# A change to a kernel

A Trainium2 kernel in raw Bass. Each change is traced through the code before it is run; then its result is given, and at the end why.

## The inputs

From the reference program:

~~~python
D_MODEL = 1024
BATCH = 1
SEQ = 512
DEPTH = 1
CHUNK = 64
PLE_DIM = 256
SB_HEADS = 8
SB_HEAD_DIM = 64
SB_WIDTH = SB_HEADS * SB_HEAD_DIM
SGU_GROUPS = 8
SGU_WIDTH = 512
SGU_GROUP_DIM = SGU_WIDTH // SGU_GROUPS
SGU_BLOCK = 128
QBLK = 128
N_EXPERTS = 32
TOP_K = 4
D_EXPERT = 1024
SWIGLU_ALPHA = 1.702
SWIGLU_LIMIT = 7.0
MOE_BLOCK = 128
EPS = 1e-6
SPLITS = (SB_WIDTH, SB_WIDTH, SB_WIDTH, SGU_WIDTH, SGU_WIDTH, D_MODEL, D_MODEL)
IN_COLS = sum(SPLITS)
kernel_name = 'hybrid_stickbreak_sgu_moe_block'
_drawn_inputs = setup_inputs
def setup_inputs(seed: int = 0) -> dict:
    key = jax.random.key(seed)
    ks = jax.random.split(key, 24)
    f32 = jnp.float32
    nrm = lambda k, shape, s: jax.random.normal(k, shape, f32) * s
    gain = lambda k, shape: 1.0 + 0.02 * jax.random.normal(k, shape, f32)
    return {
        'x': jax.random.normal(ks[0], (BATCH, SEQ, D_MODEL), f32),
        'p': jax.random.normal(ks[1], (DEPTH, BATCH, SEQ, PLE_DIM), f32),
        'g_mix': gain(ks[2], (DEPTH, D_MODEL)),
        'w_in': nrm(ks[3], (DEPTH, D_MODEL, IN_COLS), D_MODEL ** -0.5),
        'w_out_a': nrm(ks[4], (DEPTH, SB_WIDTH, D_MODEL), SB_WIDTH ** -0.5),
        'w_out_b': nrm(ks[5], (DEPTH, SGU_WIDTH, D_MODEL), SGU_WIDTH ** -0.5),
        'w_out': nrm(ks[6], (DEPTH, D_MODEL, D_MODEL), D_MODEL ** -0.5),
        'sgu_norm': gain(ks[7], (DEPTH, SGU_WIDTH)),
        'sgu_w': nrm(ks[8], (DEPTH, SGU_GROUPS, SGU_BLOCK, SGU_BLOCK), SGU_BLOCK ** -0.5),
        'sgu_b': 1.0 + 0.02 * jax.random.normal(ks[9], (DEPTH, SGU_GROUPS, SGU_BLOCK), f32),
        'g_moe': gain(ks[10], (DEPTH, D_MODEL)),
        'w_router': nrm(ks[11], (DEPTH, D_MODEL, N_EXPERTS), D_MODEL ** -0.5),
        'b_router': nrm(ks[12], (DEPTH, N_EXPERTS), 0.01),
        'w1': nrm(ks[13], (DEPTH, N_EXPERTS, D_MODEL, 2 * D_EXPERT), D_MODEL ** -0.5),
        'b1': nrm(ks[14], (DEPTH, N_EXPERTS, 2 * D_EXPERT), 0.02),
        'w2': nrm(ks[15], (DEPTH, N_EXPERTS, D_EXPERT, D_MODEL), D_EXPERT ** -0.5),
        'b2': nrm(ks[16], (DEPTH, N_EXPERTS, D_MODEL), 0.02),
        'g_ple': gain(ks[17], (DEPTH, D_MODEL)),
        'w_ple_gate': nrm(ks[18], (DEPTH, D_MODEL, D_MODEL), D_MODEL ** -0.5),
        'w_ple_proj': nrm(ks[19], (DEPTH, PLE_DIM, D_MODEL), PLE_DIM ** -0.5),
        'g_final': gain(ks[20], (D_MODEL,)),
    }
def setup_inputs(seed=0):
    import zlib
    import numpy as np
    out = dict(_drawn_inputs(seed))
    spreads = {}
    factors = {'b1': 6.145, 'b2': 7.048, 'g_ple': 45.33, 'g_final': 8.691}
    for name, (base, spread) in spreads.items():
        noise = np.random.default_rng([zlib.crc32(name.encode()), seed]).standard_normal(out[name].shape)
        drawn = base * np.exp(spread * noise) if base else spread * noise
        out[name] = jnp.asarray(drawn.astype(out[name].dtype))
    for name, factor in factors.items():
        out[name] = (out[name] * factor).astype(out[name].dtype)
    return out
~~~

## The kernel

This version passes the check below. Parts that the changes do not touch are left out, as marked.

~~~python
from contextlib import ExitStack
import concourse.bass as bass
from concourse import mybir
ALU = mybir.AluOpType
ACT = mybir.ActivationFunctionType
F32 = mybir.dt.float32
BF16 = mybir.dt.bfloat16
I32 = mybir.dt.int32
U32 = mybir.dt.uint32
AX_X = mybir.AxisListType.X
P = 128
EPS = 1e-6
SWIGLU_ALPHA = 1.702
SWIGLU_LIMIT = 7.0
TOP_K = 4
SLOTS = 64
SGU_CHUNK = 64
def hybrid_block(nc, x, p, g_mix, w_in, w_out_a, w_out_b, w_out, sgu_norm, sgu_w, sgu_b, g_moe, w_router,
                 b_router, w1, b1, w2, b2, g_ple, w_ple_gate, w_ple_proj, g_final, out, dbg=None):
    T, D = x.shape[1], x.shape[2]
    NT = T // P
    KD = D // P
    WIDTH = w_out_a.shape[1]
    KW = WIDTH // P
    HD = 64
    HP = WIDTH // (2 * HD)
    GROUPS = sgu_w.shape[1]
    E = w_router.shape[2]
    DE = w2.shape[2]
    PLE = p.shape[3]
    KP = PLE // P
    MAX_BLOCKS = (E * (SLOTS - 1) + T * TOP_K) // SLOTS
    NG = MAX_BLOCKS + 1
    ROWS = T + SLOTS
    CH = KD * WIDTH
    assert CH == 4096 and D == 1024 and DE == 1024 and NT == 4 and E == 32
    with ExitStack() as ctx:
        def sb(name, shape, dt=F32):
            return ctx.enter_context(nc.sbuf_tensor(name, shape, dt))
        def sem(name):
            return ctx.enter_context(nc.semaphore(name))
        c_rows = nc.dram_tensor("c_rows", (T, D), F32).ap()
        acc_rows = nc.dram_tensor("acc_rows", (ROWS, D), F32).ap()
        pp_rows = nc.dram_tensor("pp_rows", (T, D), F32).ap()
        acc_halves = acc_rows.rearrange("r (h n) -> (r h) n", h=2)
        arena = sb("arena", [P, 11 * CH])
        def chunk(i, lo=0, n=CH):
            return arena[:, i * CH + lo:i * CH + lo + n]
# ... lines 49 to 66 left out
        ident = sb("ident", [P, P])
        tri = sb("tri", [P, P])
        neg1 = sb("neg1", [P, P])
# ... lines 70 to 72 left out
        xT = sb("xT", [P, KD, SLOTS])
        act_work = sb("act_work", [P, 3 * 512])
        glu, sig, lin = (act_work[:, 512 * i:512 * i + 512].rearrange("p (b n) -> p b n", b=2) for i in range(3))
        out_work = sb("out_work", [P, 2 * 512])
# ... lines 77 to 83 left out
        sgu_g_c = sb("sgu_g_c", [P, KW])
        sgu_b_bc = out_work[:, 0:512].rearrange("p (g t) -> p g t", g=GROUPS // 2)
        b_router_bc = sb("b_router_bc", [P, E])
        w_router_sb = sb("w_router_sb", [P, KD, E])
        small = sb("small", [P, 64])
        bn6 = sb("bn6", [P, NT, 6])
        bn2 = sb("bn2", [P, NT, 2])
        iota_i = sb("iota_i", [P, NG], I32)
        iota_f = sb("iota_f", [P, NG])
        tok1_f = sb("tok1_f", [P, NT])
        pad_c = sb("pad_c", [P, 2])
        pad_i = sb("pad_i", [P, 6], I32)
        tok_idx = sb("tok_idx", [P, NG], I32)
        dst_idx = sb("dst_idx", [P, NG], I32)
        gate_tab = sb("gate_tab", [P, NG])
        cum_i = sb("cum_i", [P, E + 1], I32)
        side_i = sb("side_i", [P, E + 1], I32)
        perm_i = sb("perm_i", [P, E + 1], I32)
        g_idx = sb("g_idx", [SLOTS, 1], I32)
        s_idx = sb("s_idx", [P, 1], I32)
        g_moe_bc = xg
        place_oh = out_work[:, :].rearrange("p (pos e) -> p pos e", e=E)
        place_v = act_work[:, 0:E * E].rearrange("p (pos e) -> p pos e", e=E)
        ATT = (NT + 3 + 2 + 1) * P
        att_e = [chunk(9, 0, ATT), chunk(9, ATT, ATT)]
        att_s = [chunk(9, 2 * ATT, ATT), act_work[:, 0:ATT]]
        cT = out_work[:, :].rearrange("p (k t) -> p k t", k=KD)
        route = chunk(9).rearrange("p (j n) -> p j n", j=NT * TOP_K)
        lg = sb("lg", [P, NT, E])
        top_v = sb("top_v", [P, NT, 8])
        top_i = sb("top_i", [P, NT, 8], U32)
        top_f = sb("top_f", [P, NT, 8])
        onehot = xT[:, :, :].rearrange("p k s -> p (k s)").rearrange("p (t k e) -> p t k e", t=NT, k=TOP_K)
        mask = sb("mask", [P, NT, E])
        mask_b = sb("mask_b", [P, NT, E], BF16)
        gates = sb("gates", [P, NT, TOP_K])
        gsum = sb("gsum", [P, NT])
        grec = sb("grec", [P, NT])
        nmax = sb("nmax", [P, NT])
        n_blk = sb("n_blk", [P, 2, E])
        cum_f = sb("cum_f", [P, E + 1])
        heavy = sb("heavy", [P, 6, E])
        n_heavy = sb("n_heavy", [P, 8])
        base64 = sb("base64", [P, E])
        zeros_e = sb("zeros_e", [P, E])
        posm = sb("posm", [P, NT, E])
        pos = sb("pos", [P, NT * TOP_K])
        pos_i = sb("pos_i", [P, 3, NT * TOP_K], I32)
        pos_f = lg[:, 0, 0:2 * NT * TOP_K].rearrange("p (a j) -> p a j", a=2)
        load_i = pos_i[:, :, :].rearrange("p a j -> p (a j)")[:, 0:E]
        tab_t = xT[:, 0:2, :]
        ps = ctx.enter_context(nc.psum_tensor("ps", [P, 8, 512], F32))
        s = {n: sem(n) for n in (
            "small_in", "g_bc_in", "wm_in", "bias_in", "x_again", "const_dve", "const_pool", "ident_ok",
            "sq_done", "rms_ok", "sqrt_done", "xn_ok", "xT_tr", "aT_act", "aT_dve", "wm_tr", "wmT_ok",
            "unit_done", "evac_act", "evac_dve", "z_done", "tri_done",
            "abs_ok", "ln_ok", "exp_ok", "sp_ok", "sp_masked", "w_ok", "w_masked",
            "ln_stats", "ln_std", "vs_ok", "ob_ok", "ob_tmp", "merged_ok", "oa_ok",
            "h_ok", "h_sq", "h_var", "h_std", "c_ok", "c_tr", "cT_ok", "logit_done", "c_written", "acc_done",
            "top_ok", "gexp_ok", "mask_ok", "rank_done", "route_ok", "table_done", "tables_ok",
            "dve_step", "act_step", "pool_step", "bias_ok",
            "tx_done", "xg_in", "xT_ok", "hA_done", "hB_done", "glu_ok", "sig_ok", "act_ok",
            "tA_done", "actT_ok", "mm2lo_done", "y_done", "y_ok", "y_free", "sel_ok", "moe_step", "tx_turn", "dma_turn", "load_turn",
            "p_in", "p_tr", "pT_ok", "pp_done", "pp_ok", "pp_written", "pp_in", "t_sq", "t_var", "t_std", "t_rec",
            "h_tr", "hT_act", "hT_dve",
            "pg_done", "pg_sig", "h2_ok", "f_sq", "f_var", "f_std", "out_ok", "out_written",
        )}
        w1_in = [sem(f"w1_in_{j}") for j in range(4)]
        w2lo_in = [sem(f"w2lo_in_{j}") for j in range(2)]
# ... lines 153 to 155 left out
        GROUP_BUF = {"q": 2, "k": 3, "v": 6, "vs": 7, "u": 2, "ga0": 3, "ga1": 6, "gb0": 7, "gb1": 2,
                     "woa": 3, "wob": 2, "wo0": 7, "wo1": 6}
        LOAD_ORDER = ["q", "k", "v", "vs", "u", "ga0", "ga1", "gb0", "gb1", "woa", "wo1", "wo0", "wob"]
        COLS = {"q": 0, "k": 1, "v": 2, "u": 3, "vs": 4, "ga0": 5, "ga1": 6, "gb0": 7, "gb1": 8}
# ... lines 160 to 162 left out
        PER = len(fill) // HP // 2
# ... lines 164 to 175 left out
        MIX_UNITS = len(units)
        units += [("wo", j) for j in range(2 * NT)]
        ON_ACT = ("q", "v", "vs", "u", "ga0", "ga1", "gb0", "gb1", "out")
# ... lines 179 to 184 left out
        def unit_bank(u):
            return ps[:, 6 + (unit_no[u] - 1) % 2, :]
# ... lines 187 to 196 left out
        def tr_bank(t):
            return 6 * (t % 2)
        def logit_ps(t):
            return ps[:, 3 if t == NT - 1 else 2, t * E:(t + 1) * E]
        def ring_wait(eng, g):
            eng.wait_ge(ring_in[GROUP_BUF[g]], ring_count[g])
        OFF = {0: 0, 1: 512, 3: 896, 2: 1024}
        w_in_v = w_in[0].rearrange("(k p) n -> p k n", p=P)
        def ring_view(g, k=KD):
            return chunk(GROUP_BUF[g]).rearrange("p (k n) -> p k n", k=k)
# ... lines 207 to 210 left out
        wproj = chunk(10, 0, 2048).rearrange("p (k n) -> p k n", k=KP)
        p_sb = chunk(10, 2048, 1024).rearrange("p (t c) -> p t c", t=NT)
        pT = chunk(10, 3072, 1024).rearrange("p (k t) -> p k t", k=KP)
# ... lines 214 to 225 left out
        def _(sp):
# ... lines 227 to 232 left out
            for j in range(GROUPS):
                sp.dma_start(sgu_b_bc[64 * (j % 2):64 * (j % 2) + 64, j // 2, :],
                             sgu_b[0, j:j + 1, :].to_broadcast([64, P])).then_inc(s["small_in"], 16)
            sp.dma_start(b_router_bc[:], b_router[0:1, :].to_broadcast([P, E])).then_inc(s["small_in"], 16)
            sp.dma_start(w_router_sb[:], w_router[0].rearrange("(k p) e -> p k e", p=P)).then_inc(s["small_in"], 16)
            sp.dma_start(wm_raw, sgu_w[0].rearrange("g t s -> t g s")).then_inc(s["wm_in"], 16)
# ... lines 239 to 251 left out
            for g in LOAD_ORDER[:4]:
                load_group(g)
            sp.dma_start(g_moe_bc[:], g_moe[0:1, :].to_broadcast([P, D])).then_inc(s["g_bc_in"], 16)
            for i in range(3):
                sp.dma_start(bias_f32[32 * i:32 * i + 32, 0:2 * DE], b1[0]).then_inc(s["bias_in"], 16)
# ... lines 257 to 263 left out
            sp.wait_ge(s["ob_ok"], GROUPS // 2)
            sp.dma_start(wproj, w_ple_proj[0].rearrange("(k p) n -> p k n", p=P)).then_inc(s["p_in"], 16)
            sp.dma_start(p_sb, p[0, 0].rearrange("(t p) d -> p t d", p=P)).then_inc(s["p_in"], 16)
            def arrival(j, n):
                if j < 8:
                    return w1_in[j % 4], 16 * (2 * n + j // 4 + 1)
                return (w2lo_in if j < 10 else w2hi_in)[j % 2], 16 * (n + 1)
            def load_piece(j, e, side):
                k = slice(2 * (j % 4), 2 * (j % 4) + 2)
                if j < 8:
                    dst = w1_buf[:, side, j // 4, k, :]
                    src = w1_v[:, e, k, DE * (j // 4):DE * (j // 4 + 1)]
                else:
                    h2 = slice(2 * (j % 2), 2 * (j % 2) + 2)
                    dst = w2lo_buf[:, side, h2, :] if j < 10 else w2hi_buf[:, h2, :]
                    src = w2_v[:, e, 2 * (j - 8):2 * (j - 8) + 2, :]
                sp.dma_start(dst, src).then_inc(arrival(j, 0)[0], 16)
            def load_first(js, e):
                for i, j in enumerate(js):
                    if i >= 3:
                        sp.wait_ge(*arrival(js[i - 3], e))
                    load_piece(j, e, e)
# ... lines 286 to 291 left out
            load_first(range(6), 1)
            sp.wait_ge(s["pp_ok"], NT)
            sp.dma_start(pp_rows.rearrange("(t p) n -> p t n", p=P), pp_out).then_inc(s["pp_written"], 16)
            sp.wait_ge(s["pp_written"], 16)
            sp.wait_ge(s["tables_ok"], 1)
            sp.wait_ge(s["xg_in"], 16)
            load_first(range(6, 10), 1)
# ... lines 299 to 301 left out
            with sp.Fori(2, E) as pos_:
# ... lines 303 to 306 left out
                AT = 4
# ... lines 308 to 329 left out
            wg_v = w_ple_gate[0].rearrange("(k p) n -> p k n", p=P)
            sp.wait_ge(s["hA_done"], nb)
            sp.dma_start(wg[:, :, 0:512], wg_v[:, :, 0:512]).then_inc(wg_in[0], 16)
            sp.wait_ge(s["acc_done"], 16 * (NT + 1) + nb * 16)
            for t in range(NT):
                sp.dma_start(hf[:, t, :], acc_rows[t * P:(t + 1) * P, :]).then_inc(acc_in[t], 16)
                if t == 1:
                    sp.dma_start(wg[:, :, 512:], wg_v[:, :, 512:]).then_inc(wg_in[1], 16)
            sp.dma_start(gf_bc, g_final.rearrange("(a d) -> a d", a=1).to_broadcast([P, D])).then_inc(s["pp_in"], 16)
            sp.dma_start(pp, pp_rows.rearrange("(t p) n -> p t n", p=P)).then_inc(s["pp_in"], 16)
            for t in range(NT):
# ... lines 341 to 346 left out
        def _(pe):
            def wait_unit_bank(u):
                n = unit_no[u]
                if n > 2:
                    e, c = evac_of[units[n - 3]]
                    pe.wait_ge(s[e], c)
# ... lines 353 to 364 left out
            def product_T(u, w, j, rhs, nk):
                for k in range(nk):
                    last = pe.matmul(unit_bank(u), w[:, k, j * P:(j + 1) * P], rhs[:, k, :],
                                     start=(k == 0), stop=(k == nk - 1))
                return last
# ... lines 370 to 454 left out
            def c_transposes(t):
                pe.wait_ge(s["c_ok"], t + 1)
                for k in range(KD):
                    last = pe.transpose(ps[:, k // 4, (k % 4) * P:(k % 4 + 1) * P], xs[:, t, k * P:(k + 1) * P],
                                        ident[:, :])
                last.then_inc(s["c_tr"], 1)
            def logits(t):
                pe.wait_ge(s["cT_ok"], t + 1)
                for k in range(KD):
                    last = pe.matmul(logit_ps(t), cT[:, k, :], w_router_sb[:, k, :],
                                     start=(k == 0), stop=(k == KD - 1))
                last.then_inc(s["logit_done"], 1)
# ... lines 467 to 481 left out
            pe.wait_ge(s["h_ok"], 2 * NT)
            for k in range(KP):
                for t in range(NT):
                    last = pe.transpose(ps[:, 6 + k, t * P:(t + 1) * P], p_sb[:, t, k * P:(k + 1) * P], ident[:, :])
            last.then_inc(s["p_tr"], 1)
            logits(3)
            pe.wait_ge(s["mask_ok"], 2)
            for t in range(NT):
                for t2 in range(t + 1):
                    pe.matmul(ps[:, 2, t * E:(t + 1) * E], (upper_b if t2 == t else ones_b)[:, :], mask_b[:, t2, :],
                              start=(t2 == 0), stop=(t2 == t))
            for t in range(NT):
                last = pe.matmul(ps[:, 2, NT * E:(NT + 1) * E], ones_b[:, :], mask_b[:, t, :],
                                 start=(t == 0), stop=(t == NT - 1))
            last.then_inc(s["rank_done"], 1)
            pe.wait_ge(s["pT_ok"], 1)
            for t in range(NT):
                if t > 1:
                    pe.wait_ge(s["pp_ok"], t - 1)
                for n in range(2):
                    for k in range(KP):
                        last = pe.matmul(ps[:, 4 + 2 * (t % 2) + n, :], pT[:, k, t * P:(t + 1) * P],
                                         wproj[:, k, n * 512:(n + 1) * 512], start=(k == 0), stop=(k == KP - 1))
                last.then_inc(s["pp_done"], 1)
            for j in range(NT * TOP_K):
                if j % TOP_K == 0:
                    pe.wait_ge(s["route_ok"], j // TOP_K + 1)
                last = pe.matmul(ps[:, 0, 0:2 * NG], route[:, j, 0:P], route[:, j, P:P + 2 * NG],
                                 start=(j == 0), stop=(j == NT * TOP_K - 1))
            last.then_inc(s["table_done"], 1)
            def x_transposes():
                for k in range(KD):
                    last = pe.transpose(ps[:, 3, k * SLOTS:(k + 1) * SLOTS], xg[0:SLOTS, k * P:(k + 1) * P],
                                        ident[0:SLOTS, 0:SLOTS])
                last.then_inc(s["tx_done"], 1)
            def act_transposes(g, b):
                pe.wait_ge(s["act_ok"], 2 * g + b + 1)
                for c in range(2):
                    last = pe.transpose(ps[:, 4 + b, c * P:(c + 1) * P], glu[:, b, c * P:(c + 1) * P], ident[:, :])
                last.then_inc(s["tA_done"], 1)
            pe.wait_ge(s["xg_in"], 16)
            x_transposes()
            def experts_block(g, e, n_load, side):
                pe.wait_ge(s["sel_ok"], e + 1)
                pe.wait_ge(s["xT_ok"], g + 1)
                for b in range(2):
# ... lines 528 to 531 left out
                    for k in range(KD):
# ... lines 533 to 536 left out
                        for half in range(2):
                            last = pe.matmul(ps[64 * half:64 * half + 64, b, :], xT[:, k, :],
                                             w1_buf[:, side, b, k, 512 * half:512 * half + 512],
                                             start=False, stop=(k == KD - 1), skip_group_check=True)
                    last.then_inc(s["hA_done" if b == 0 else "hB_done"], 1)
                pe.wait_ge(s["xg_in"], 16 * g + 32)
                pe.sem_inc(s["tx_turn"], 1)
# ... lines 544 to 549 left out
                for b in range(2):
                    pe.wait_ge(s["actT_ok"], 2 * g + b + 1)
                    w2 = (w2lo_buf[:, side], w2hi_buf)[b]
                    for k in range(4):
# ... lines 554 to 560 left out
                        for half in range(2):
                            last = pe.matmul(ps[64 * half:64 * half + 64, 2, :],
                                             actT[:, b, k % 2, 64 * (k // 2):64 * (k // 2) + 64],
                                             w2[:, k, 512 * half:512 * half + 512],
                                             start=False, stop=(b == 1 and k == 3), skip_group_check=True)
                    last.then_inc(s["mm2lo_done" if b == 0 else "y_done"], 1)
            with pe.Fori(0, E) as e:
                first = pe.value_load(cum_i[0:1, bass.ds(e, 1)], min_val=0, max_val=MAX_BLOCKS)
# ... lines 569 to 577 left out
            def h_transposes(t):
                pe.wait_ge(acc_in[t], 16)
                if t > 1:
                    pe.wait_ge(s["hT_act"], t - 1)
                    pe.wait_ge(s["hT_dve"], t - 1)
                for k in range(KD):
                    last = pe.transpose(ps[:, tr_bank(t) + k // 4, (k % 4) * P:(k % 4 + 1) * P],
                                        hf[:, t, k * P:(k + 1) * P], ident[:, :])
                last.then_inc(s["h_tr"], 1)
            def gate(t):
                pe.wait_ge(s["hT_act"], t + 1)
                pe.wait_ge(s["hT_dve"], t + 1)
                for n in range(2):
                    if t == 0:
                        pe.wait_ge(wg_in[n], 16)
                    if t:
                        pe.wait_ge(s["pg_sig"], 2 * (t - 1) + n + 1)
                    for k in range(KD):
                        last = pe.matmul(ps[:, 2 + n, :], hT[t][:, k, :], wg[:, k, n * 512:(n + 1) * 512],
                                         start=(k == 0), stop=(k == KD - 1))
                    last.then_inc(s["pg_done"], 1)
# ... lines 599 to 604 left out
        def _(act):
# ... lines 606 to 657 left out
            def square_h(t):
                act.wait_ge(s["h_ok"], 2 * (t + 1))
                act.activation(ps[:, 4:6, :].rearrange("p b n -> p (b n)"), h[:, t, :], ACT.Square,
                               accum_out=small[:, 20 + t:21 + t]).then_inc(s["h_sq"], 1)
                act.wait_ge(s["h_var"], t + 1)
                act.activation(small[:, 28 + t:29 + t], small[:, 24 + t:25 + t], ACT.Sqrt).then_inc(s["h_std"], 1)
            def cT_copy(t):
                act.wait_ge(s["c_tr"], t + 1)
                act.activation(cT[:, :, :].rearrange("p k t -> p (k t)"), ps[:, 0:2, :].rearrange("p b n -> p (b n)"),
                               ACT.Copy).then_inc(s["cT_ok"], 1)
# ... lines 668 to 678 left out
            for t in range(NT):
                if t in (0, NT - 1):
                    act.wait_ge(s["top_ok"], 1 + t // (NT - 1))
                last = act.activation(gates[:, t, :], top_v[:, t, 0:TOP_K], ACT.Exp, bias=nmax[:, t:t + 1],
                                      accum_out=gsum[:, t:t + 1])
            last.then_inc(s["gexp_ok"], 1)
            for t in range(NT):
                act.wait_ge(s["pp_done"], t + 1)
                act.activation(pp_out[:, t, :], ps[:, 4 + 2 * (t % 2):6 + 2 * (t % 2), :].rearrange("p b n -> p (b n)"),
                               ACT.Copy).then_inc(s["pp_ok"], 1)
            def x_copy():
                act.activation(xT[:, :, :].rearrange("p k s -> p (k s)"), ps[:, 3, :], ACT.Copy).then_inc(s["xT_ok"], 1)
            act.wait_ge(s["tx_done"], 1)
            x_copy()
# ... lines 693 to 703 left out
            def hT_copy(t):
                act.wait_ge(s["h_tr"], t + 1)
                for k in range(KD // 2):
                    last = act.activation(hT[t][:, k, :], ps[:, tr_bank(t), k * P:(k + 1) * P], ACT.Copy,
                                          scale=g_ple_c[:, k:k + 1])
                last.then_inc(s["hT_act"], 1)
# ... lines 710 to 736 left out
        def _(dve):
            done = [0]
            def link(ins):
                done[0] += 1
                ins.then_inc(s["dve_step"], 1)
                dve.wait_ge(s["dve_step"], done[0])
            link(dve.memset(zeros_e[:], 0.0))
            for t in range(NT):
# ... lines 745 to 749 left out
                dve.tensor_scalar(xs[:, t, :], xs[:, t, :], small[:, 16 + t:17 + t], None,
                                  ALU.mult).then_inc(s["xn_ok"], 1)
            dve.wait_ge(s["small_in"], 16 * (5 + GROUPS))
            dve.wait_ge(s["xT_tr"], 1)
            for k in range(1, KD, 2):
                dve.tensor_scalar(aT[:, k, :], ps[:, k, :], g_mix_c[:, k:k + 1], None, ALU.mult).then_inc(s["aT_dve"], 1)
            dve.wait_ge(s["wm_tr"], 1)
            link(dve.tensor_copy(wmT[:, :, :].rearrange("p g t -> p (g t)"),
# ... lines 758 to 782 left out
            def sigmoid(u):
                g, j = u
                e, c = evac_of[u]
                dve.wait_ge(s[e], c)
                gt = (gateA if g[1] == "a" else gateB)[:, 4 * int(g[2]) + j, :]
                link(dve.tensor_scalar(gt, gt, 1.0, None, ALU.add))
                link(dve.reciprocal(gt, gt))
            for kind, a in pe_plan:
# ... lines 791 to 794 left out
                elif kind == "unit" and a == ("vs", 3):
                    dve.wait_ge(s["evac_act"], evac_of[a][1])
                    for t in range(NT):
                        link(dve.bn_stats(bn6[:, t, :], vs[:, t, :]))
                        link(dve.bn_aggr(bn2[:, t, :], bn6[:, t, :]))
                    dve.tensor_scalar(small[:, 8:12], bn2[:, :, 1], EPS, None, ALU.add).then_inc(s["ln_stats"], 1)
                elif kind == "ln":
                    dve.wait_ge(s["ln_std"], 1)
                    link(dve.reciprocal(small[:, 56:60], small[:, 12:16]))
                    for t in range(NT):
                        dve.tensor_scalar(vs[:, t, :], vs[:, t, :], bn2[:, t, 0:1], small[:, 56 + t:57 + t],
                                          ALU.subtract, ALU.mult).then_inc(s["vs_ok"], 1)
                elif kind == "z":
                    zs = [ps[:, 3 * i:3 * i + 3, :].rearrange("p b n -> p (b n)")[:, 0:ATT] for i in range(2)]
                    for i in range(2):
                        dve.wait_ge(s["ln_ok"], 2 * a + i + 1)
                        dve.scalar_tensor_tensor(out=att_s[i], in0=zs[i], scalar=0.0, in1=att_e[i],
                                                 op0=ALU.max, op1=ALU.add).then_inc(s["sp_ok"], 1)
            dve.wait_ge(s["x_again"], 16 * NT)
            dve.wait_ge(s["g_bc_in"], 16)
            for t in range(NT):
# ... lines 816 to 827 left out
                dve.scalar_tensor_tensor(out=xs[:, t, :], in0=h[:, t, :], scalar=small[:, 60 + t % 2:61 + t % 2],
                                         in1=g_moe_bc[:, :], op0=ALU.mult, op1=ALU.mult).then_inc(s["c_ok"], 1)
            dve.wait_ge(s["const_pool"], 1)
            link(dve.tensor_copy(iota_f[:, :], iota_i[:, :]))
            for ts in (range(NT - 1), range(NT - 1, NT)):
# ... lines 833 to 839 left out
                link(last)
                dve.tensor_scalar(nmax[:, sl], top_v[:, sl, 0], -1.0, None, ALU.mult).then_inc(s["top_ok"], 1)
                for t in ts:
                    last = dve.max_index(top_i[:, t, :], top_v[:, t, :], lg[:, t, :])
                link(last)
                link(dve.tensor_copy(top_f[:, sl, :], top_i[:, sl, :]))
                for t in ts:
                    last = dve.tensor_tensor(onehot[:, t, :, :],
                                             top_f[:, t, 0:TOP_K].unsqueeze(2).to_broadcast([P, TOP_K, E]),
                                             iota_f[:, 0:E].unsqueeze(1).to_broadcast([P, TOP_K, E]), ALU.is_equal)
                link(last)
                for t in ts:
                    last = dve.tensor_reduce(mask[:, t, :], onehot[:, t, :, :].rearrange("p k e -> p e k"), AX_X,
                                             ALU.add)
                link(last)
                dve.tensor_copy(mask_b[:, sl, :], mask[:, sl, :]).then_inc(s["mask_ok"], 1)
            dve.wait_ge(s["gexp_ok"], 1)
            link(dve.reciprocal(grec[:, :], gsum[:, :]))
            link(dve.tensor_tensor(gates[:, :, :], gates[:, :, :], grec[:, :].unsqueeze(2).to_broadcast([P, NT, TOP_K]),
                                   ALU.mult))
            dve.wait_ge(s["rank_done"], 1)
            cnt = ps[:, 2, NT * E:(NT + 1) * E]
            link(dve.tensor_scalar(n_blk[:, 1, :], cnt, float(SLOTS), 1.0, ALU.is_gt, ALU.add))
            for j in range(2, T // SLOTS):
                link(dve.scalar_tensor_tensor(out=n_blk[:, j % 2, :], in0=cnt, scalar=float(SLOTS * j),
                                              in1=n_blk[:, (j - 1) % 2, :], op0=ALU.is_gt, op1=ALU.add))
            nb = n_blk[:, (T // SLOTS - 1) % 2, :]
            N2 = E - 2
            hv, cnt_h, hi_n, lo_n, t0, t1 = (heavy[:, i, 2:E] for i in range(6))
            n_h, n_l, n_m, x_h, x_h1 = (n_heavy[:, i:i + 1] for i in range(5))
            link(dve.tensor_scalar(hv, nb[:, 2:E], 1.0, None, ALU.is_gt))
            link(dve.tensor_tensor_scan(cnt_h, zeros_e[:, 2:E], hv, 0.0, ALU.add, ALU.add))
            dve.tensor_copy(n_h, heavy[:, 1, E - 1:E])
            link(dve.tensor_scalar(n_l, heavy[:, 1, E - 1:E], -1.0, float(N2), ALU.mult, ALU.add))
            link(dve.tensor_tensor(n_m, n_h, n_l, ALU.min))
            link(dve.tensor_tensor(x_h, n_h, n_m, ALU.subtract))
            dve.tensor_scalar(x_h1, x_h, -1.0, None, ALU.add)
            dve.tensor_tensor(hi_n, cnt_h, hv, ALU.subtract)
            dve.tensor_tensor(heavy[:, 4, 0:1], nb[:, 1:2], nb[:, 0:1], ALU.is_lt)
            link(dve.tensor_tensor(heavy[:, 4, 1:2], nb[:, 1:2], nb[:, 0:1], ALU.is_ge))
            link(dve.tensor_tensor(lo_n, iota_f[:, 0:N2], hi_n, ALU.subtract))
            dve.tensor_scalar(t0, hi_n, x_h1, 0.0, ALU.subtract, ALU.max)
            link(dve.tensor_scalar(t1, lo_n, n_m, None, ALU.min))
            dve.tensor_tensor(t0, t0, hi_n, ALU.add)
            link(dve.scalar_tensor_tensor(out=t1, in0=t1, scalar=x_h, in1=lo_n, op0=ALU.add, op1=ALU.add))
            link(dve.tensor_tensor(t0, t0, t1, ALU.subtract))
            link(dve.tensor_tensor(t0, t0, hv, ALU.mult))
            place = heavy[:, 4, :]
            link(dve.scalar_tensor_tensor(out=t0, in0=t0, scalar=2.0, in1=t1, op0=ALU.add, op1=ALU.add))
            link(dve.tensor_tensor(place_oh, place.unsqueeze(1).to_broadcast([P, E, E]),
                                   iota_f[:, 0:E].unsqueeze(2).to_broadcast([P, E, E]), ALU.is_equal))
            link(dve.tensor_tensor(place_v, place_oh, nb.unsqueeze(1).to_broadcast([P, E, E]), ALU.mult))
            link(dve.tensor_reduce(heavy[:, 2, :], place_v, AX_X, ALU.add))
            link(dve.memset(cum_f[:, 0:1], 0.0))
            link(dve.tensor_tensor_scan(cum_f[:, 1:E + 1], zeros_e[:, :], heavy[:, 2, :], 0.0, ALU.add, ALU.add))
            link(dve.tensor_copy(cum_i[:, :], cum_f[:, :]))
            link(dve.scalar_tensor_tensor(out=place_v, in0=place_oh, scalar=float(SLOTS),
                                          in1=cum_f[:, 0:E].unsqueeze(2).to_broadcast([P, E, E]),
                                          op0=ALU.mult, op1=ALU.mult))
            link(dve.tensor_reduce(base64[:, :], place_v.rearrange("p pos e -> p e pos"), AX_X, ALU.add))
            link(dve.tensor_tensor(posm[:, :, :], ps[:, 2, 0:NT * E].rearrange("p (t e) -> p t e", t=NT),
                                   base64[:, :].unsqueeze(1).to_broadcast([P, NT, E]), ALU.add))
            dve.wait_ge(s["c_written"], 16 * NT)
            for t in range(NT):
                last = dve.tensor_tensor(onehot[:, t, :, :], onehot[:, t, :, :],
                                         posm[:, t, :].unsqueeze(1).to_broadcast([P, TOP_K, E]), ALU.mult)
            link(last)
            link(dve.tensor_reduce(pos[:, :], onehot[:, :, :, :].rearrange("p t k e -> p (t k) e"), AX_X, ALU.add))
            link(dve.tensor_copy(pos_i[:, 0, :], pos[:, :]))
            link(dve.tensor_scalar(pos_i[:, 1, :], pos_i[:, 0, :], 6, None, ALU.arith_shift_right))
            link(dve.tensor_scalar(pos_i[:, 2, :], pos_i[:, 0, :], SLOTS - 1, None, ALU.bitwise_and))
            link(dve.tensor_copy(pos_f[:, :, :], pos_i[:, 1:3, :]))
            for t in range(NT):
                ks = slice(TOP_K * t, TOP_K * t + TOP_K)
                shape = [P, TOP_K, NG]
                io = iota_f[:, :].unsqueeze(1).to_broadcast(shape)
                hot = route[:, ks, P:P + NG]
                for d in range(2):
                    dve.tensor_tensor(route[:, ks, SLOTS * d:SLOTS * d + SLOTS], io,
                                      pos_f[:, 1, ks].unsqueeze(2).to_broadcast(shape), ALU.is_equal)
                link(dve.tensor_tensor(hot, io, pos_f[:, 0, ks].unsqueeze(2).to_broadcast(shape), ALU.is_equal))
                link(dve.tensor_tensor(route[:, ks, P + NG:P + 2 * NG], hot,
                                       gates[:, t, :].unsqueeze(2).to_broadcast(shape), ALU.mult))
                dve.tensor_scalar(hot, hot, tok1_f[:, t:t + 1], None, ALU.mult).then_inc(s["route_ok"], 1)
            link(dve.tensor_tensor(place_v, place_oh, iota_f[:, 0:E].unsqueeze(1).to_broadcast([P, E, E]), ALU.mult))
            link(dve.tensor_reduce(heavy[:, 3, :], place_v, AX_X, ALU.add))
            link(dve.tensor_scalar(cum_f[:, :], iota_f[:, 0:E + 1], heavy[:, 3, 0:1], None, ALU.add))
            link(dve.tensor_copy(side_i[:, :], cum_f[:, :]))
            link(dve.tensor_scalar(side_i[:, :], side_i[:, :], 1, None, ALU.bitwise_and))
            dve.tensor_copy(load_i[:, 2:E], iota_i[:, 2:E])
            dve.tensor_copy(load_i[:, 0:2], heavy[:, 3, 0:2])
            link(dve.memset(perm_i[:, E:E + 1], 0))
            link(dve.tensor_copy(perm_i[:, 0:E], heavy[:, 3, :]))
            dve.wait_ge(s["table_done"], 1)
            tab = ps[:, 0, 0:NG]
            dve.tensor_scalar(tok_idx[:, :], tab, -1.0, 0.0, ALU.add, ALU.max)
            dve.tensor_copy(gate_tab[:, :], ps[:, 0, NG:2 * NG])
            dve.tensor_scalar(tab_t[:, 0, :], tab, 0.0, pad_c[:, 0:1], ALU.is_equal, ALU.mult)
            link(dve.tensor_scalar(tab_t[:, 1, :], tab, 2.0, pad_c[:, 1:2], ALU.mult, ALU.add))
            link(dve.tensor_tensor(dst_idx[:, :], tab_t[:, 0, :], tab_t[:, 1, :], ALU.add))
            dve.sem_inc(s["tables_ok"], 1)
            dve.sem_inc(s["y_ok"], 1)
            STEPS = 10
            def experts_block(g):
                for b in range(2):
                    hh = ps[:, b, :].rearrange("p (n two) -> p n two", two=2)
                    dve.wait_ge(s["hA_done" if b == 0 else "hB_done"], g + 1)
                    dve.tensor_scalar(glu[:, b, :], hh[:, :, 0], SWIGLU_LIMIT, None, ALU.min).then_inc(s["glu_ok"], 1)
                    dve.tensor_scalar(lin[:, b, :], hh[:, :, 1], SWIGLU_LIMIT, -SWIGLU_LIMIT, ALU.min,
                                      ALU.max).then_inc(s["moe_step"], 1)
                    dve.wait_ge(s["sig_ok"], 2 * g + b + 1)
                    dve.tensor_tensor(glu[:, b, :], glu[:, b, :], sig[:, b, :], ALU.mult).then_inc(s["moe_step"], 1)
                    dve.wait_ge(s["moe_step"], 4 * g + 2 * b + 2)
                    dve.scalar_tensor_tensor(out=glu[:, b, :], in0=lin[:, b, :], scalar=1.0, in1=glu[:, b, :],
                                             op0=ALU.add, op1=ALU.mult).then_inc(s["act_ok"], 1)
                dve.wait_ge(s["y_done"], g + 1)
                dve.wait_ge(s["acc_done"], 16 * g + 16 * (NT + 1))
                dve.tensor_scalar(y_sb[:, :], ps[:, 2, :], gate_tab[:, bass.ds(g, 1)], None,
                                  ALU.mult).then_inc(s["y_ok"], 1)
            def selector(e):
                side = dve.value_load(side_i[0:1, bass.ds(e, 1)], min_val=0, max_val=1)
                expert = dve.value_load(perm_i[0:1, bass.ds(e, 1)], min_val=0, max_val=E - 1)
                dve.tensor_copy(sel_cur[:, bass.ds(side, 1), :].rearrange("p o s -> p (o s)"),
                                sel_sb[:, bass.ds(expert, 1)].to_broadcast([96, SLOTS])).then_inc(s["sel_ok"], 1)
            selector(0)
            with dve.Fori(0, E) as e:
# ... lines 966 to 970 left out
            def hT_copy(t):
                dve.wait_ge(s["h_tr"], t + 1)
                for k in range(KD // 2, KD):
                    last = dve.tensor_scalar(hT[t][:, k, :], ps[:, tr_bank(t) + 1, (k % 4) * P:(k % 4 + 1) * P],
                                             g_ple_c[:, k:k + 1], None, ALU.mult)
                last.then_inc(s["hT_dve"], 1)
# ... lines 977 to 983 left out
            for t in range(NT):
# ... lines 985 to 999 left out
                for n in range(2):
                    sl = slice(512 * n, 512 * n + 512)
                    dve.scalar_tensor_tensor(out=outs_sb[:, t, sl], in0=hf[:, t, sl], scalar=small[:, 63:64],
                                             in1=gf_bc[:, sl], op0=ALU.mult, op1=ALU.mult).then_inc(s["out_ok"], 1)
        @block.gpsimd
        def _(pool):
            done = [0]
            def link(ins):
                done[0] += 1
                ins.then_inc(s["pool_step"], 1)
                pool.wait_ge(s["pool_step"], done[0])
# ... lines 1011 to 1042 left out
            pool.sem_inc(s["bias_ok"], 1)
            pool.dma_start(acc_rows[T:ROWS, :], x[0, 0:SLOTS, :]).then_inc(s["acc_done"], 16)
            def mask_diagonals(a):
                for t in range(NT):
                    d = a[:, OFF[t]:OFF[t] + P]
                    last = pool.affine_select(out=d, in_=d, pattern=[[1, P]], compare_op=ALU.is_gt, fill=0.0,
                                              base=0, channel_multiplier=-1)
                return last
            for hp in range(HP):
                for i in range(2):
# ... lines 1053 to 1057 left out
            for t in range(NT):
                pool.wait_ge(s["h_ok"], 2 * (t + 1))
                pool.dma_start(acc_rows[t * P:(t + 1) * P, :], h[:, t, :]).then_inc(s["acc_done"], 16)
                pool.wait_ge(s["c_ok"], t + 1)
                pool.dma_start(c_rows[t * P:(t + 1) * P, :], xs[:, t, :]).then_inc(s["c_written"], 16)
            def gather():
                pool.indirect_dma_start(out=xg[0:SLOTS, :], out_offset=None, in_=c_rows,
                                        in_offset=bass.IndirectOffsetOnAxis(ap=g_idx[:, 0:1], axis=0),
                                        ).then_inc(s["xg_in"], 16)
            pool.wait_ge(s["tables_ok"], 1)
            link(pool.tensor_copy(g_idx[:, :], tok_idx[0:SLOTS, 0:1]))
            pool.wait_ge(s["c_written"], 16 * NT)
            gather()
            base = done[0]
            def gather_next(g, n):
                pool.wait_ge(s["tx_done"], g + 1)
                pool.tensor_copy(g_idx[:, :], tok_idx[0:SLOTS, bass.ds(g + 1, 1)]).then_inc(s["pool_step"], 1)
                pool.wait_ge(s["pool_step"], base + n)
                pool.sem_inc(s["dma_turn"], 1)
                gather()
            def scatter(g, n):
                pool.wait_ge(s["acc_done"], 16 * g + 16 * (NT + 1))
                pool.tensor_copy(s_idx[:, :], dst_idx[:, bass.ds(g, 1)]).then_inc(s["pool_step"], 1)
                pool.wait_ge(s["pool_step"], base + n)
                pool.wait_ge(s["y_ok"], g + 2)
                pool.sem_inc(s["dma_turn"], 1)
                pool.indirect_dma_start(out=acc_halves, out_offset=bass.IndirectOffsetOnAxis(ap=s_idx[:, 0:1], axis=0),
                                        in_=y_sb[:, :], in_offset=None, compute_op=ALU.add).then_inc(s["acc_done"], 16)
            gather_next(0, 1)
            n_all = pool.value_load(cum_i[0:1, E:E + 1], min_val=E, max_val=MAX_BLOCKS)
            with pool.Fori(1, n_all) as g:
                gather_next(g, 2 * g)
                scatter(g - 1, 2 * g + 1)
            scatter(n_all - 1, 2 * n_all)
_INS = ["x", "p", "g_mix", "w_in", "w_out_a", "w_out_b", "w_out", "sgu_norm", "sgu_w", "sgu_b", "g_moe", "w_router",
        "b_router", "w1", "b1", "w2", "b2", "g_ple", "w_ple_gate", "w_ple_proj", "g_final"]
def kernel(**inputs):
# ... lines 1095 to 1100 left out
    for name in _INS:
        a = _np.ascontiguousarray(inputs[name])
        arrays[f"in_{name}_dram"] = a
        args.append(nc.dram_tensor(f"in_{name}_dram", a.shape, _mybir.dt.from_np(a.dtype), kind="ExternalInput").ap())
    shape = inputs["x"].shape
    args.append(nc.dram_tensor("out_0_dram", shape, _mybir.dt.float32, kind="ExternalOutput").ap())
# ... lines 1107 to 1110 left out
~~~

## The check

Each version is built for the chip and then run in the instruction-level simulator with its race detector on. The run must end, and the outputs must be finite and agree with the reference within bounds. A version can fail by a data race, a semaphore race, a deadlock, NaN or inf, wrong values, a read of memory that it has not written, or a refusal by the build. The simulator fills memory that was never written with NaN and refuses most reads of bytes that still belong to an earlier tile.

## Change 1, to the kernel above

~~~diff
--- before.py
+++ after.py
@@ -102,8 +102,8 @@
         g_idx = sb("g_idx", [SLOTS, 1], I32)
         s_idx = sb("s_idx", [P, 1], I32)
         g_moe_bc = xg
-        place_oh = out_work[:, :].rearrange("p (pos e) -> p pos e", e=E)
-        place_v = act_work[:, 0:E * E].rearrange("p (pos e) -> p pos e", e=E)
+        place_terms = out_work[:, 0:3 * E + 1]
+        place_col = out_work[:, 128:130]
         ATT = (NT + 3 + 2 + 1) * P
         att_e = [chunk(9, 0, ATT), chunk(9, ATT, ATT)]
         att_s = [chunk(9, 2 * ATT, ATT), act_work[:, 0:ATT]]
@@ -124,15 +124,15 @@
         cum_f = sb("cum_f", [P, E + 1])
         heavy = sb("heavy", [P, 6, E])
         n_heavy = sb("n_heavy", [P, 8])
-        base64 = sb("base64", [P, E])
         zeros_e = sb("zeros_e", [P, E])
         posm = sb("posm", [P, NT, E])
         pos = sb("pos", [P, NT * TOP_K])
         pos_i = sb("pos_i", [P, 3, NT * TOP_K], I32)
         pos_f = lg[:, 0, 0:2 * NT * TOP_K].rearrange("p (a j) -> p a j", a=2)
         load_i = pos_i[:, :, :].rearrange("p a j -> p (a j)")[:, 0:E]
-        tab_t = xT[:, 0:2, :]
+        tab_t = mask[:, :, :].rearrange("p (a t) e -> p a (t e)", a=2)
         ps = ctx.enter_context(nc.psum_tensor("ps", [P, 8, 512], F32))
+        place_sums = ps[:, 1, 0:3 * E + 1]
         s = {n: sem(n) for n in (
             "small_in", "g_bc_in", "wm_in", "bias_in", "x_again", "const_dve", "const_pool", "ident_ok",
             "sq_done", "rms_ok", "sqrt_done", "xn_ok", "xT_tr", "aT_act", "aT_dve", "wm_tr", "wmT_ok",
@@ -140,7 +140,7 @@
             "abs_ok", "ln_ok", "exp_ok", "sp_ok", "sp_masked", "w_ok", "w_masked",
             "ln_stats", "ln_std", "vs_ok", "ob_ok", "ob_tmp", "merged_ok", "oa_ok",
             "h_ok", "h_sq", "h_var", "h_std", "c_ok", "c_tr", "cT_ok", "logit_done", "c_written", "acc_done",
-            "top_ok", "gexp_ok", "mask_ok", "rank_done", "route_ok", "table_done", "tables_ok",
+            "top_ok", "gexp_ok", "mask_ok", "rank_done", "route_ok", "place_ok", "place_done", "table_done", "first_ok", "tables_ok",
             "dve_step", "act_step", "pool_step", "bias_ok",
             "tx_done", "xg_in", "xT_ok", "hA_done", "hB_done", "glu_ok", "sig_ok", "act_ok",
             "tA_done", "actT_ok", "mm2lo_done", "y_done", "y_ok", "y_free", "sel_ok", "moe_step", "tx_turn", "dma_turn", "load_turn",
@@ -494,21 +494,35 @@
                 last = pe.matmul(ps[:, 2, NT * E:(NT + 1) * E], ones_b[:, :], mask_b[:, t, :],
                                  start=(t == 0), stop=(t == NT - 1))
             last.then_inc(s["rank_done"], 1)
+            def projection(t, n):
+                if n == 0 and t > 1:
+                    pe.wait_ge(s["pp_ok"], t - 1)
+                for k in range(KP):
+                    last = pe.matmul(ps[:, 4 + 2 * (t % 2) + n, :], pT[:, k, t * P:(t + 1) * P],
+                                     wproj[:, k, n * 512:(n + 1) * 512], start=(k == 0), stop=(k == KP - 1))
+                if n == 1:
+                    last.then_inc(s["pp_done"], 1)
+            def table(t):
+                pe.wait_ge(s["route_ok"], t + 1)
+                for j in range(TOP_K * t, TOP_K * t + TOP_K):
+                    last = pe.matmul(ps[:, 0, 0:2 * NG], route[:, j, 0:P], route[:, j, P:P + 2 * NG],
+                                     start=(j == 0), stop=(j == NT * TOP_K - 1))
+                return last
             pe.wait_ge(s["pT_ok"], 1)
-            for t in range(NT):
-                if t > 1:
-                    pe.wait_ge(s["pp_ok"], t - 1)
-                for n in range(2):
-                    for k in range(KP):
-                        last = pe.matmul(ps[:, 4 + 2 * (t % 2) + n, :], pT[:, k, t * P:(t + 1) * P],
-                                         wproj[:, k, n * 512:(n + 1) * 512], start=(k == 0), stop=(k == KP - 1))
-                last.then_inc(s["pp_done"], 1)
-            for j in range(NT * TOP_K):
-                if j % TOP_K == 0:
-                    pe.wait_ge(s["route_ok"], j // TOP_K + 1)
-                last = pe.matmul(ps[:, 0, 0:2 * NG], route[:, j, 0:P], route[:, j, P:P + 2 * NG],
-                                 start=(j == 0), stop=(j == NT * TOP_K - 1))
-            last.then_inc(s["table_done"], 1)
+            projection(0, 0)
+            projection(0, 1)
+            projection(1, 0)
+            pe.wait_ge(s["place_ok"], 1)
+            pe.matmul(place_sums, neg1[0:E, :], place_terms[0:E, :], start=True, stop=True).then_inc(s["place_done"], 1)
+            projection(1, 1)
+            projection(2, 0)
+            projection(2, 1)
+            table(0)
+            projection(3, 0)
+            table(1)
+            projection(3, 1)
+            table(2)
+            table(3).then_inc(s["table_done"], 1)
             def x_transposes():
                 for k in range(KD):
                     last = pe.transpose(ps[:, 3, k * SLOTS:(k + 1) * SLOTS], xg[0:SLOTS, k * P:(k + 1) * P],
@@ -857,13 +871,14 @@
             link(dve.reciprocal(grec[:, :], gsum[:, :]))
             link(dve.tensor_tensor(gates[:, :, :], gates[:, :, :], grec[:, :].unsqueeze(2).to_broadcast([P, NT, TOP_K]),
                                    ALU.mult))
+            place, nb = mask[:, 0, :], mask[:, 1, :]
             dve.wait_ge(s["rank_done"], 1)
             cnt = ps[:, 2, NT * E:(NT + 1) * E]
             link(dve.tensor_scalar(n_blk[:, 1, :], cnt, float(SLOTS), 1.0, ALU.is_gt, ALU.add))
             for j in range(2, T // SLOTS):
-                link(dve.scalar_tensor_tensor(out=n_blk[:, j % 2, :], in0=cnt, scalar=float(SLOTS * j),
-                                              in1=n_blk[:, (j - 1) % 2, :], op0=ALU.is_gt, op1=ALU.add))
-            nb = n_blk[:, (T // SLOTS - 1) % 2, :]
+                link(dve.scalar_tensor_tensor(out=nb if j == T // SLOTS - 1 else n_blk[:, j % 2, :], in0=cnt,
+                                              scalar=float(SLOTS * j), in1=n_blk[:, (j - 1) % 2, :],
+                                              op0=ALU.is_gt, op1=ALU.add))
             N2 = E - 2
             hv, cnt_h, hi_n, lo_n, t0, t1 = (heavy[:, i, 2:E] for i in range(6))
             n_h, n_l, n_m, x_h, x_h1 = (n_heavy[:, i:i + 1] for i in range(5))
@@ -875,8 +890,8 @@
             link(dve.tensor_tensor(x_h, n_h, n_m, ALU.subtract))
             dve.tensor_scalar(x_h1, x_h, -1.0, None, ALU.add)
             dve.tensor_tensor(hi_n, cnt_h, hv, ALU.subtract)
-            dve.tensor_tensor(heavy[:, 4, 0:1], nb[:, 1:2], nb[:, 0:1], ALU.is_lt)
-            link(dve.tensor_tensor(heavy[:, 4, 1:2], nb[:, 1:2], nb[:, 0:1], ALU.is_ge))
+            dve.tensor_tensor(place[:, 0:1], nb[:, 1:2], nb[:, 0:1], ALU.is_lt)
+            link(dve.tensor_tensor(place[:, 1:2], nb[:, 1:2], nb[:, 0:1], ALU.is_ge))
             link(dve.tensor_tensor(lo_n, iota_f[:, 0:N2], hi_n, ALU.subtract))
             dve.tensor_scalar(t0, hi_n, x_h1, 0.0, ALU.subtract, ALU.max)
             link(dve.tensor_scalar(t1, lo_n, n_m, None, ALU.min))
@@ -884,21 +899,20 @@
             link(dve.scalar_tensor_tensor(out=t1, in0=t1, scalar=x_h, in1=lo_n, op0=ALU.add, op1=ALU.add))
             link(dve.tensor_tensor(t0, t0, t1, ALU.subtract))
             link(dve.tensor_tensor(t0, t0, hv, ALU.mult))
-            place = heavy[:, 4, :]
-            link(dve.scalar_tensor_tensor(out=t0, in0=t0, scalar=2.0, in1=t1, op0=ALU.add, op1=ALU.add))
-            link(dve.tensor_tensor(place_oh, place.unsqueeze(1).to_broadcast([P, E, E]),
-                                   iota_f[:, 0:E].unsqueeze(2).to_broadcast([P, E, E]), ALU.is_equal))
-            link(dve.tensor_tensor(place_v, place_oh, nb.unsqueeze(1).to_broadcast([P, E, E]), ALU.mult))
-            link(dve.tensor_reduce(heavy[:, 2, :], place_v, AX_X, ALU.add))
-            link(dve.memset(cum_f[:, 0:1], 0.0))
-            link(dve.tensor_tensor_scan(cum_f[:, 1:E + 1], zeros_e[:, :], heavy[:, 2, :], 0.0, ALU.add, ALU.add))
-            link(dve.tensor_copy(cum_i[:, :], cum_f[:, :]))
-            link(dve.scalar_tensor_tensor(out=place_v, in0=place_oh, scalar=float(SLOTS),
-                                          in1=cum_f[:, 0:E].unsqueeze(2).to_broadcast([P, E, E]),
-                                          op0=ALU.mult, op1=ALU.mult))
-            link(dve.tensor_reduce(base64[:, :], place_v.rearrange("p pos e -> p e pos"), AX_X, ALU.add))
+            link(dve.scalar_tensor_tensor(out=place[:, 2:E], in0=t0, scalar=2.0, in1=t1, op0=ALU.add, op1=ALU.add))
+            link(dve.tensor_tensor(mask[:, 2:4, :], mask[:, 0:2, :], ident[:, 0:E].unsqueeze(1).to_broadcast([P, 2, E]),
+                                   ALU.mult))
+            link(dve.tensor_reduce(place_col, mask[:, 2:4, :], AX_X, ALU.add))
+            p_place, p_blocks = place_col[:, 0:1], place_col[:, 1:2]
+            dve.tensor_scalar(place_terms[:, 0:E], place, p_place, p_blocks, ALU.is_gt, ALU.mult)
+            dve.tensor_scalar(place_terms[:, E:2 * E + 1], iota_f[:, 0:E + 1], p_place, p_blocks, ALU.is_gt, ALU.mult)
+            link(dve.tensor_scalar(place_terms[:, 2 * E + 1:3 * E + 1], iota_f[:, 0:E], p_place, tok1_f[:, 0:1],
+                                   ALU.is_equal, ALU.mult))
+            dve.sem_inc(s["place_ok"], 1)
+            dve.wait_ge(s["place_done"], 1)
+            link(dve.tensor_scalar(mask[:, 2, :], place_sums[:, 0:E], -float(SLOTS), None, ALU.mult))
             link(dve.tensor_tensor(posm[:, :, :], ps[:, 2, 0:NT * E].rearrange("p (t e) -> p t e", t=NT),
-                                   base64[:, :].unsqueeze(1).to_broadcast([P, NT, E]), ALU.add))
+                                   mask[:, 2, :].unsqueeze(1).to_broadcast([P, NT, E]), ALU.add))
             dve.wait_ge(s["c_written"], 16 * NT)
             for t in range(NT):
                 last = dve.tensor_tensor(onehot[:, t, :, :], onehot[:, t, :, :],
@@ -921,17 +935,17 @@
                 link(dve.tensor_tensor(route[:, ks, P + NG:P + 2 * NG], hot,
                                        gates[:, t, :].unsqueeze(2).to_broadcast(shape), ALU.mult))
                 dve.tensor_scalar(hot, hot, tok1_f[:, t:t + 1], None, ALU.mult).then_inc(s["route_ok"], 1)
-            link(dve.tensor_tensor(place_v, place_oh, iota_f[:, 0:E].unsqueeze(1).to_broadcast([P, E, E]), ALU.mult))
-            link(dve.tensor_reduce(heavy[:, 3, :], place_v, AX_X, ALU.add))
-            link(dve.tensor_scalar(cum_f[:, :], iota_f[:, 0:E + 1], heavy[:, 3, 0:1], None, ALU.add))
-            link(dve.tensor_copy(side_i[:, :], cum_f[:, :]))
+            dve.tensor_scalar(cum_i[:, :], place_sums[:, E:2 * E + 1], -1.0, None, ALU.mult)
+            link(dve.tensor_scalar(cum_f[:, 0:E], place_sums[:, 2 * E + 1:3 * E + 1], -1.0, -1.0, ALU.mult, ALU.add))
+            link(dve.tensor_scalar(side_i[:, :], iota_f[:, 0:E + 1], cum_f[:, 0:1], None, ALU.add))
             link(dve.tensor_scalar(side_i[:, :], side_i[:, :], 1, None, ALU.bitwise_and))
             dve.tensor_copy(load_i[:, 2:E], iota_i[:, 2:E])
-            dve.tensor_copy(load_i[:, 0:2], heavy[:, 3, 0:2])
-            link(dve.memset(perm_i[:, E:E + 1], 0))
-            link(dve.tensor_copy(perm_i[:, 0:E], heavy[:, 3, :]))
+            dve.tensor_copy(load_i[:, 0:2], cum_f[:, 0:2])
+            dve.memset(perm_i[:, E:E + 1], 0)
+            dve.tensor_copy(perm_i[:, 0:E], cum_f[:, 0:E])
             dve.wait_ge(s["table_done"], 1)
             tab = ps[:, 0, 0:NG]
+            dve.tensor_scalar(g_idx[:, :], ps[0:SLOTS, 0, 0:1], -1.0, 0.0, ALU.add, ALU.max).then_inc(s["first_ok"], 1)
             dve.tensor_scalar(tok_idx[:, :], tab, -1.0, 0.0, ALU.add, ALU.max)
             dve.tensor_copy(gate_tab[:, :], ps[:, 0, NG:2 * NG])
             dve.tensor_scalar(tab_t[:, 0, :], tab, 0.0, pad_c[:, 0:1], ALU.is_equal, ALU.mult)
@@ -1064,10 +1078,10 @@
                 pool.indirect_dma_start(out=xg[0:SLOTS, :], out_offset=None, in_=c_rows,
                                         in_offset=bass.IndirectOffsetOnAxis(ap=g_idx[:, 0:1], axis=0),
                                         ).then_inc(s["xg_in"], 16)
+            pool.wait_ge(s["c_written"], 16 * NT)
+            pool.wait_ge(s["first_ok"], 1)
+            gather()
             pool.wait_ge(s["tables_ok"], 1)
-            link(pool.tensor_copy(g_idx[:, :], tok_idx[0:SLOTS, 0:1]))
-            pool.wait_ge(s["c_written"], 16 * NT)
-            gather()
             base = done[0]
             def gather_next(g, n):
                 pool.wait_ge(s["tx_done"], g + 1)
~~~

### Trace

1. Hunks in order.
- `place_oh`/`place_v` give way to `place_terms = out_work[:, 0:97]` and `place_col = out_work[:, 128:130]`.
- `base64` is removed. `tab_t` moves from `xT` to `mask`. `place_sums = ps[:, 1, 0:97]` is added.
- Semaphores `place_ok`, `place_done` and `first_ok` are added.
- PE: the projections are split. One matmul goes into bank 1, and the bank 0 table matmuls are interleaved with the projections.
- DVE: `nb` and `place` move to `mask[:, 1]` and `mask[:, 0]`. The one-hot arithmetic becomes a diagonal extraction plus the PE sum.
- DVE: `cum_i`, `side_i` and `perm_i` come from `place_sums`. DVE writes `g_idx` and raises `first_ok`.
- Pool: the first gather waits on `first_ok`, ahead of `tables_ok`, and one `link` is removed.

2. Shapes. MAX_BLOCKS = (32·63 + 2048)//64 = 63, so NG = 64. `mask` is [128,4,32], and its view "p (a t) e -> p a (t e)" is [128,2,64], which matches `tab` with 64 columns. `place_terms` needs 32 + 33 + 32 = 97 columns. It ends before column 128, so `place_col` is disjoint. SBUF shrinks by `base64`.

3. Does the new `nb` chain hold? T//SLOTS = 8. j=2 writes `n_blk[0]`, j=3 `n_blk[1]`, and so on until j=6 writes `n_blk[0]`. j=7 reads `(7-1)%2 = 0` and writes `mask[:, 1]`. Every step is linked. The old `mask` contents were last read by the `mask_b` copy that increments `mask_ok`. PE waits `mask_ok` 2 before `rank_done`, and DVE waits `rank_done` before these writes. PE reads only `mask_b`.

4. `place[:, 0:1]` is unlinked, with the linked `place[:, 1:2]` behind it. `place[:, 2:E]` is written by a linked instruction. `t0` stays in `heavy[:, 4, 2:E]` and is read before any reuse. All 32 columns of `mask[:, 0]` are therefore written before the diagonal multiply. That multiply reads `mask[:, 0:2]` and writes `mask[:, 2:4]`, with no overlap.

5. Diagonal. `ident[:, 0:E]` keeps column p on partition p, so the reduce of [P,2,E] gives `place_col` = (place[p], nb[p]) for p < 32. Both instructions are linked. `ident` was already used by PE before `xT_tr`, which DVE waits on. `tok1_f` must be complete; its writer is unseen, but DVE has passed `const_pool`, and the old code read it at a comparable point in the stream.

6. Values. First term: column e sums (place[e] > place[p])·nb[p], the blocks before expert e. Multiplying the negative sum by -64 gives the old `base64[e]`. Second term: positions 0..32 sum nb over smaller places, the old cumulative table, with position 0 giving 0 and position 32 the total. Third: the match at a position gives p+1, since `tok_idx` is `tab - 1` and `tok1_f[:, 0]` therefore holds p+1. `-1·ps - 1` gives p, the old `perm`. The sign relies on `neg1` being all -1; its fill is in lines left out, and only its name and shape are printed. All the numbers are small integers, exact in fp32. PSUM reads into int32 outputs already occur for `tok_idx`.

7. The matmul operands: lhsT [32,128], rhs [32,97], output [128,97], all fp32 and 388 bytes in one bank. Both inputs start at partition 0. The two unlinked terms precede the linked third on one queue, and `dve.sem_inc(place_ok)` comes after that wait. A sequencer increment can outrun engine work in general; here the preceding `dve.wait_ge` on the last term's completion holds it back.

8. Is `out_work` free? `cT` aliases it and PE reads `cT` in `logits(3)`. That precedes `rank_done` on PE, where matmuls complete in program order per the Trainium skill's TensorE page, so the DVE writes follow. The old `place_oh` covered all 1024 columns in the same window.

9. Is bank 1 free? Its previous content was the `c_transposes` output read by ACT `cT_copy`; `logits(3)` waits `cT_ok` 4. DVE reads `place_sums` after `place_done`. The next PE write to bank 1 is `experts_block` b=1, behind `sel_ok`, which `selector(0)` raises after all table reads. DVE reads bank 1 for `cum_i` while PE may write banks 0 and 4–7: different banks.

10. Do interleaved groups disturb the table? Per the Trainium skill's PSUM page `first_mm` clears only the bank it writes, on the touched quadrants. Table start occurs at j=0 only, in bank 0, while projections use 4–7. `start=True` in bank 1 happens earlier and elsewhere.

11. Deadlock. PE runs projections (0,0), (0,1), (1,0), then waits `place_ok`. DVE reaches it after `gexp_ok` and `rank_done`, neither of which needs `place_done`. `projection(2,0)` needs `pp_ok` 1 from `pp_done` 1. `projection(3,0)` needs `pp_ok` 2 from `pp_done` 2, raised by (1,1) already issued. `projection(3,1)` needs no wait of its own, because `pp_ok` 2 covered banks 6 and 7 together. `table(0)` and `table(1)` wait `route_ok` 1 and 2; DVE needs only `place_done` and `c_written` for these, with no dependence on later projections. `table(3)` raises `table_done` last.

12. Moving the first gather earlier removes the `tables_ok` wait from the chain `xg_in` → `tx_done` → ACT `x_copy`. Does ACT then overwrite live data in `xT`? `onehot` lives there; its last read is the linked `pos` reduce, before `route_ok`. `tab_t`, which would have collided, is now in `mask`, whose row 2 was last read by the linked `posm` add.

13. Does PE read tables too soon? `cum_i` is unlinked but ahead of the linked `cum_f`, and both precede `first_ok`; `side_i` is linked. PE's `value_load(cum_i…)` follows `xg_in`, hence `first_ok`. SP and Pool wait `tables_ok` for `perm_i` and `tok_idx`. Could PE overwrite bank 0 while `gate_tab` is read? `sel_ok` is awaited first in `experts_block`, and DVE reaches `selector(0)` after linked `tab_t` and `dst_idx`. `x_transposes` uses bank 3, away from the bank 0 reads. The left-out ACT and PE expert lines cannot be checked further.

14. `g_idx`: DVE writes [64,1] from PSUM partitions 0–63 and raises `first_ok` on completion. Pool waits it, then gathers. Its next write follows `tx_done` 1, after that gather. `xg` held `g_moe_bc`, last read before `c_ok` 4; Pool's waits on `c_ok` order this. With the `link` gone, `done[0]` and the real `pool_step` count both drop by one, so base+1 still matches the first copy.

15. `load_i` aliases `pos_i`, last read by the linked `pos_f` copy. `cum_f[:, 32]` is unwritten, but only 0:32 is read. `perm_i[:, E]` is still set by memset.

16. Weighing. No fault was found. The riskiest access is ACT's earlier write of `xT`, closed by `tab_t = mask[...]` and the linked `pos` reduce; beside it stands the bank 0 read against the expert matmuls, closed by `pe.wait_ge(s["sel_ok"], e + 1)`. What remains open is the unseen fill of `neg1` and the unseen expert lines. The forecast is a pass.

Verdict before the run: it passes the check (chance of passing: 86 in 100).

### Result

The version passed the check.

## Why change 1 passed

A near version failed with a data race:

~~~text
RaceCondition: Single-core race (core 0)
WRITE(xT) without proper synchronization with prior op READ(xT) which is DVE instruction #233, but this WRITE is only synchronized with DVE instructions through #228.
Prior Instruction I-2611 : DVE TensorTensor wait:S[dve_step]>=140 out=[dt.int32@dst_idx_set:[[64, 128], [1, 64]]] in=[dt.float32@xT_set:[[512, 128], [1, 64]], dt.float32@xT_set+64:[[512, 128], [1, 64]]] op=AluOpType.add  update:S[dve_step]++1
Current Instruction I-1995 : ACT Activation wait:S[tx_done]>=1 out=[dt.float32@xT_set:[[512, 128], [1, 512]]] in=[dt.float32@ps_set+1536:[[4096, 128], [1, 512]], 0, 1, 0] func=ActivationFunctionType.Copy  update:S[xT_ok]++1
~~~

From that version to this one:

~~~diff
--- before.py
+++ after.py
@@ -131,5 +131,5 @@
         pos_f = lg[:, 0, 0:2 * NT * TOP_K].rearrange("p (a j) -> p a j", a=2)
         load_i = pos_i[:, :, :].rearrange("p a j -> p (a j)")[:, 0:E]
-        tab_t = xT[:, 0:2, :]
+        tab_t = mask[:, :, :].rearrange("p (a t) e -> p a (t e)", a=2)
         ps = ctx.enter_context(nc.psum_tensor("ps", [P, 8, 512], F32))
         place_sums = ps[:, 1, 0:3 * E + 1]
~~~

The easiest place to break is `xT`. Pool's first `gather()` used to follow `pool.wait_ge(s["tables_ok"], 1)`, which DVE raises after the linked `dst_idx` add. It now follows `first_ok`, raised by the `g_idx` write. From there `xg_in`, `x_transposes` and `tx_done` lead to ACT's `x_copy`, which overwrites all 512 columns of `xT`, and nothing in that chain waits for later DVE work.

The near version kept `tab_t = xT[:, 0:2, :]`. Its message names the `dst_idx` add, DVE #233, reading `xT` and `xT+64`, against ACT's Copy with `tx_done>=1`, ordered only through DVE #228. Counting back over the four printed instructions between them (`tok_idx`, `gate_tab`, two `tab_t` writes), #228 is the `g_idx` write. In the earlier passing kernel the `tables_ok` wait protected the same alias.

Here `tab_t = mask[:, :, :]...` moves both the writes and the read out of `xT`. The remaining DVE use of `xT` is `onehot`, whose last read is the linked `pos` reduce, ahead of `first_ok`. `mask` itself is free: `place` was last read by `place_terms` work, `nb` by the linked diagonal multiply, row 3 by the linked `place_col` reduce and row 2 by the linked `posm` add.

The rule, from the message: a write must be ordered after every earlier read of the same bytes, and a semaphore covers only work issued up to its increment.

On a chip. No chip run of this version is shown, and a pass in the simulator leaves that open.

The trace in hindsight. The forecast was right. Step 12 decided it, tracing `tables_ok` out of the chain to `x_copy` and closing the alias with `mask`. It accounts only for row 2, though `tab_t` covers all four rows; rows 0, 1 and 3 were last read for `place_terms`, before `place_ok`. Step 13's remark that `tables_ok` is waited for `perm_i` rests on left-out lines: its only printed reader is DVE's own `value_load` in `selector`. Steps 5, 6 and 13 leaned on left-out lines for `tok1_f`, for the fill of `neg1` and for the expert lines; the pass settles those doubts in the simulator only.

To carry over. When a consumer's start is moved to an earlier semaphore, follow its chain to every buffer it overwrites, and check each alias of those buffers for producer-side reads issued after the new increment.
